# A change to a kernel

A Trainium2 kernel in raw Bass. Each change is traced through the code before it is run; then its result is given, and at the end why.

## The inputs

From the reference program:

~~~python
D_MODEL = 1024
BATCH = 1
SEQ = 256
DEPTH = 2
HEAD_DIM = 64
ROPE_THETA = 500000.0
ROPE_FRAC = 4
EPS = 1e-6
Q_BLOCK = 128
A_WIDTH = D_MODEL // 2
A_GROUPS = 4
A_GDIM = A_WIDTH // A_GROUPS
A_CHUNK = 128
B_HEADS = 8
B_QK_DIM = 32
B_V_DIM = 2 * B_QK_DIM
B_WIDTH = B_HEADS * B_V_DIM
C_WIDTH = D_MODEL // 2
C_KERNEL = 31
D_HEADS = 8
D_KV_GROUPS = 2
D_WIDTH = D_HEADS * HEAD_DIM
CMP_BLOCK = 32
CMP_STRIDE = 16
CMP_HIDDEN = 2 * HEAD_DIM
SLC_BLOCK = 64
SLC_TOPK = 16
WINDOW = 512
MEM_TOKENS = 256
M_HEADS = 4
M_WIDTH = M_HEADS * HEAD_DIM
MIX_WIDTH = A_WIDTH + B_WIDTH + M_WIDTH
EVEN_SPLITS = (A_WIDTH, A_WIDTH, A_WIDTH,
               2 * B_HEADS * B_QK_DIM, 2 * B_HEADS * B_QK_DIM, B_WIDTH, B_WIDTH,
               M_WIDTH, M_WIDTH)
ODD_SPLITS = (C_WIDTH, C_WIDTH, C_WIDTH,
              D_WIDTH, 6 * D_KV_GROUPS * HEAD_DIM, 3 * D_HEADS, D_WIDTH,
              M_WIDTH, M_WIDTH)
EVEN_IN = sum(EVEN_SPLITS)
ODD_IN = sum(ODD_SPLITS)
D_RNN = D_MODEL
def setup_inputs(seed=0):
    out = dict(first_inputs(seed))
    for name, value in second_inputs(seed + 1).items():
        if name != "x":
            out[name + "_2"] = value
    return out
def setup_inputs(seed=0):
    import zlib
    import numpy as np
    out = dict(_drawn_inputs(seed))
    spreads = {}
    factors = {'mem_norm': 7.841,
     'l0_a_vnorm': 4.243,
     'l0_b_qnorm': 2.963,
     'l0_b_knorm': 2.703,
     'l0_b_lk1': 2.986,
     'l0_b_lq2': 8.0,
     'l0_b_subln': 3.196,
     'l0_m_qnorm': 8.0,
     'l0_m_knorm': 8.0,
     'l1_c_conv_b': 3.689,
     'l1_c_norm': 3.106,
     'l1_d_qnorm': 7.143,
     'l1_d_knorm': 7.319,
     'l1_d_cmp_pos_k': 8.0,
     'l1_d_cmp_pos_v': 8.0,
     'l1_m_qnorm': 8.0,
     'l1_m_knorm': 8.0,
     'norm_mix_g_2': 2.896,
     'norm_ffn_g_2': 3.319,
     'lru_ba_2': 8.0,
     'lru_bx_2': 5.959,
     'kv_ada_b_2': 6.417,
     'kv_norm_g_2': 8.0,
     'mla_kv_latent_g_2': 8.0,
     'mla_q_latent_g_2': 8.0,
     'final_g_2': 2.812}
    for name, (base, spread) in spreads.items():
        noise = np.random.default_rng([zlib.crc32(name.encode()), seed]).standard_normal(out[name].shape)
        drawn = base * np.exp(spread * noise) if base else spread * noise
        out[name] = __import__('jax').numpy.asarray(drawn.astype(out[name].dtype))
    for name, factor in factors.items():
        out[name] = (out[name] * factor).astype(out[name].dtype)
    return out
~~~

## The kernel

This version passes the check below. Parts that the changes do not touch are left out, as marked.

~~~python
import math
from contextlib import ExitStack
import numpy as np
import concourse.bass as bass
from concourse import mybir
F32 = mybir.dt.float32
F32R = mybir.dt.float32r
I32 = mybir.dt.int32
U32 = mybir.dt.uint32
ALU = mybir.AluOpType
ACT = mybir.ActivationFunctionType
AX = mybir.AxisListType
P = 128
S = 256
NT = S // P
# ... lines 16 to 19 left out
TINY = 1.1754944e-38
B_HEADS, B_DK, B_DV = 8, 32, 64
M_HEADS, HD = 4, 64
# ... lines 23 to 33 left out
MLA_HEADS, QK_NOPE, QK_ROPE, V_HEAD = 16, 64, 32, 64
QK = QK_NOPE + QK_ROPE
# ... lines 36 to 54 left out
        inv = (np.float32(ROPE_THETA) ** (-np.arange(half, dtype=np.float32) / half)).astype(np.float32)
# ... lines 56 to 66 left out
    def __call__(self, ins, sem=None, wait=True):
        sem = self.own if sem is None else sem
# ... lines 69 to 74 left out
def build(nc, I, out, upto=99):
# ... lines 76 to 79 left out
    def sem(name):
        of_stage.append(nc.alloc_semaphore(name))
        return of_stage[-1]
# ... lines 83 to 98 left out
    def place(name, shape, dt=F32, size=None):
# ... lines 100 to 108 left out
    ident = place("ident", [P, P])
# ... lines 110 to 112 left out
    X = place("x_res", [P, NT, D])
# ... lines 114 to 120 left out
    HT = place("h_t", [P, KD, S])
# ... lines 122 to 127 left out
    for name, rows in VECTORS:
# ... lines 129 to 144 left out
        def __call__(self, name, shape, dt=F32):
# ... lines 146 to 150 left out
    zone = Zone()
    bank_pair = nc.alloc_psum_tensor("bank_pair", [P, 2, 512], F32)
    banks = [bank_pair[:, i, :] for i in range(2)] + [nc.alloc_psum_tensor(f"bank{i}", [P, 512], F32) for i in range(2, 8)]
    pe_order, act_order, dve_order, pool_order = (lasting(x) for x in ("pe_order", "act_order", "dve_order", "pool_order"))
# ... lines 155 to 167 left out
    def wide(w, k, total, groups=2, width=512):
# ... lines 169 to 240 left out
        for _ in range(n):
# ... lines 242 to 254 left out
        steps, loads, steps_planned = 0, 0, 0
        total = 2 * EARLY_TILES
# ... lines 257 to 285 left out
        owners.extend(owner(i, t) for i, _, _, _, t in todo)
        m0 = modulation.steps
        plan = mod_steps if type(mod_steps) is list else [mod_steps] * len(todo)
        before = lambda j: m0 + sum(plan[:max(j, 0)])
# ... lines 290 to 416 left out
        zone.at = mark
    def project_rows(name, rows, order, evac, normed_at, gains=None, gated=False, ready=None, at_act=None, at_dve=None,
                     at_pe=None, mod_steps=(0, 0), plain=0):
# ... lines 420 to 436 left out
        turned, src_high, src_low, w_high, w_low, used = (
            sem(f"rows{n}_{x}") for x in ("turned", "src_high", "src_low", "w_high", "w_low", "used"))
        slices = [(i, m) for i in range(len(ps)) for m in range(K)]
        plan = [mod_steps[i] * (m + 1) // K - mod_steps[i] * m // K for i, m in slices]
        at_act, at_dve, at_pe, ready = at_act or {}, at_dve or {}, at_pe or {}, ready or {}
# ... lines 442 to 574 left out
        zone.at = mark
# ... lines 576 to 702 left out
        v0 = small[0] + 16 * len(loads)
# ... lines 704 to 737 left out
    def group_norms(f, eng, ss, todo, mean_done, root_done, sq):
        p = todo[0][0].shape[0]
        at, c = [], 0
        for src, _, _, _ in todo:
# ... lines 742 to 744 left out
        for i in range(len(todo) + 2):
            if i < len(todo):
                src, _, _, d = todo[i]
                G = src.shape[1]
# ... lines 749 to 753 left out
                squared = f(nc.vector.tensor_tensor(view, src, src, ALU.mult), wait=False)
# ... lines 755 to 761 left out
            if i >= 2:
                d = todo[i - 2][3]
                means = ss[0:p, 0, at[i - 2]]
                eng.wait_ge(dve_order, summed_last[i - 2])
# ... lines 766 to 768 left out
        eng.wait_ge(dve_order, counts[dve_order.num])
        inverse_root(f, ss[0:p, 0, 0:c], ss[0:p, 1, 0:c], ss[0:p, 2, 0:c], mean_done, root_done, eng)
        scaled = None
        for i in range(len(todo) + 1):
            now = None
            if i < len(todo):
                src, dst, _, d = todo[i]
                G = src.shape[1]
                now = f(nc.vector.tensor_tensor(dst, src, ss[0:p, 1, at[i]].unsqueeze(2).broadcast_to([p, G, d]), ALU.mult),
                        wait=False)
            if i >= 1:
                src, dst, gain, d = todo[i - 1]
                G = src.shape[1]
                if len(gain.shape) == 2:
                    gain = gain[0:p].unsqueeze(1).broadcast_to([p, G, d])
                eng.wait_ge(dve_order, scaled)
# ... lines 785 to 791 left out
    def ropes(f, eng, todo, half, tmp):
        before = None
        room = tmp.shape[1] // 2
        used = [0, 0]
        for i in range(len(todo) + 1):
            now = None
            if i < len(todo):
                x, cos, sin = todo[i]
                p, G, _ = x.shape
                assert 4 * G * half <= room
                c = cos.unsqueeze(1).broadcast_to([p, G, half])
                s = sin.unsqueeze(1).broadcast_to([p, G, half])
                o = (i % 2) * room
                v = [tmp[0:p, o + a * G * half:o + (a + 1) * G * half].rearrange("p (g h) -> p g h", h=half) for a in range(4)]
                x1, x2 = x[:, :, 0:half], x[:, :, half:2 * half]
                if i >= 2:
                    eng.wait_ge(dve_order, used[i % 2])
                for out, a, b in ((v[0], x1, c), (v[1], x2, s), (v[2], x1, s), (v[3], x2, c)):
                    products = f(nc.vector.tensor_tensor(out, a, b, ALU.mult), wait=False)
                now = (x1, x2, v, products)
            if before is not None:
                x1, x2, v, products = before
                eng.wait_ge(dve_order, products)
# ... lines 815 to 951 stand in the diff
            return
        v0 = small[0] + 16 * len(loads)
        with StageBlock() as block:
            @block.sync
            def _(sp):
                load_small(sp, loads)
                if prefetch_to is not None:
                    load_panels(sp, prefetch_to)
            if act_body:
                @block.scalar
                def _(act):
                    if loads or early:
                        act.wait_ge(small_loaded, v0)
                    act_body(act_f.on(act), act)
            if dve_body:
                @block.vector
                def _(dve):
                    if loads or early:
                        dve.wait_ge(small_loaded, v0)
                    dve_body(dve_f.on(dve), dve)
            if pool_body:
                @block.gpsimd
                def _(pool):
                    if loads or early:
                        pool.wait_ge(small_loaded, v0)
                    pool_body(pool_f.on(pool), pool)
            if pe_body:
                @block.tensor
                def _(pe):
                    if loads or early:
                        pe.wait_ge(small_loaded, v0)
                    pe_body(pe_f.on(pe), pe)
    causal = zone("causal_mask", [P, S])
# ... lines 985 to 998 left out
    MKT = zone("mem_k_t", [P, 2, 2, S])
    MV = zone("mem_v", [P, 2, NT, 256])
    keep_first = zone.at
    ss = zone("sums", [P, 3, 80])
    P0 = zone("even_in", [P, NT, EVEN_IN])
# ... lines 1004 to 1226 left out
    def ranges_evac(dst, ranges, width):
        def evac(f, who, i, t, bank, free):
# ... lines 1229 to 1231 left out
            for j, (a, b, fn) in enumerate(parts):
                last = j == len(parts) - 1
                if who == "v":
                    ins = nc.vector.tensor_copy(dst[:, t, a:b], bank[:, a - c0:b - c0])
                else:
                    ins = nc.scalar.activation(dst[:, t, a:b], bank[:, a - c0:b - c0], FUNCS[fn])
                f(ins, free if last else None, wait=False)
# ... lines 1239 to 1242 left out
            n = min(512, width - c0)
            return "v" if all(fn == "copy" for a, b, fn in ranges if max(a, c0) < min(b, c0 + n)) else "a"
        return owner
# ... lines 1246 to 1256 stand in the diff
            if gate is None:
                f(nc.vector.tensor_tensor(xs, bank[:, :], xs, ALU.add), free)
            else:
                tmp = gate[1][:, 0:512]
                f(nc.vector.tensor_tensor(tmp, bank[:, :], gate[0][:, i * 512:(i + 1) * 512], ALU.mult), free)
# ... lines 1262 to 1264 left out
    zone.at = behind_rows
    mix = zone("mix", [P, NT, MIX])
    bg = zone("b_gains", [P, 2, B_DK])
    mg = zone("m_qgain", [P, HD])
    rp = zone("rope4", [P, NT, 8])
    lamv = zone("lambda_vecs", [P, 4, B_DK])
    subln = zone("b_subln", [P, B_DV])
# ... lines 1272 to 1274 left out
    lam = zone("lambda", [P, 4])
    QT = zone("b_q_t", [P, 2 * B_HEADS, S])
# ... lines 1277 to 1282 left out
    KT = lambda b, n: P0[:, 0:n, 1536 + b * P:1536 + (b + 1) * P]
    MQT = lambda h, t: P0[:, t, 2048 + h * P:2048 + (h + 1) * P]
# ... lines 1285 to 1289 left out
    def even_input():
# ... lines 1291 to 1304 left out
        mem_squared, mem_mean, mem_root, mem_normed, mem_turned, mem_copied = (
            sem(f"even_mem_{x}") for x in ("squared", "mean", "root", "normed", "turned", "copied"))
        mem_k, mem_sq = (P0[:, :, c:c + 512] for c in (MEM_K, MEM_SQ))
        slices = [(i, k) for i in range(NP) for k in range(KD)]
        room = HT[:, :, :].rearrange("p k s -> p (k s)")
        batches = []
        c = 0
        for panels_of in (((0, 1536, 512, bg[:, 0, :], B_DK), (1, 2048, 512, bg[:, 1, :], B_DK)),
                          ((2, 512, 512, vgain[:, :], P), (3, 3584, 256, mg[:, :], HD))):
            batch, o = [], 0
            for i, a, w, gain, d in panels_of:
                for t in range(NT):
                    G = w // d
# ... lines 1318 to 1333 left out
        def dve_work(f, dve):
            def ready():
# ... lines 1336 to 1435 left out
        with StageBlock() as block:
# ... lines 1437 to 1553 left out
            def _(act):
# ... lines 1555 to 1575 left out
                def copy_mem():
                    for l in range(2):
                        act.wait_ge(mem_turned, l + 1)
                        nc.scalar.activation(MKT[:, l, :, :].rearrange("p b s -> p (b s)"), banks[4 + l][:, :], ACT.Copy,
                                             scale=C("mem_k_gain", l)).then_inc(mem_copied, 1)
# ... lines 1581 to 1605 left out
                for q, (i, k) in enumerate(slices):
# ... lines 1607 to 1609 left out
                    if q == max(15, at["lambda"] + 1):
                        act.wait_ge(lam_prod, 2)
                        nc.scalar.activation(lam[:, 0:2], lam[:, 0:2], ACT.Exp).then_inc(lam_exp, 1)
# ... lines 1613 to 1621 left out
                    if i == 0:
                        nc.scalar.activation(HTH[:, k, :], HT[:, k, :], ACT.Copy).then_inc(src_high, 1)
# ... lines 1624 to 1651 left out
            def _(pool):
                nc.gpsimd.memset(QT[:, :, :], 0.0).then_inc(cleared_q, 1)
                pool.wait_ge(small_loaded, v0)
                nc.gpsimd.affine_select(out=wst[:, :, :], in_=wst[:, :, :], compare_op=ALU.is_ge, fill=0.0, base=0,
                                        pattern=[[0, A_GROUPS], [1, P]], channel_multiplier=-1).then_inc(masked, 1)
                pool.wait_ge(qk_turned, 4)
                for t in range(NT):
# ... lines 1659 to 1675 stand in the diff
        heads = lambda a: a.rearrange("p t (h d) -> p t h d", d=B_DV)
        b_rows, b_gate = mix[:, :, 512:1024], P0[:, :, 3072:3584]
# ... lines 1678 to 1684 left out
        def dve_gate(f, dve):
            gain = subln[:, :].unsqueeze(1).broadcast_to([P, B_HEADS, B_DV])
            for t in range(NT):
                g = b_gate[:, t, :].rearrange("p (h d) -> p h d", d=B_DV)
                f(v.scalar_tensor_tensor(g, g, 1.0 - LAM_INIT, gain, ALU.mult, ALU.mult), wait=False)
        def dve_memory(f, dve):
            f(v.tensor_tensor(mix[:, :, 1024:1280], mix[:, :, 1024:1280], P0[:, :, 3840:4096], ALU.mult), rows_m, wait=False)
            dve.wait_ge(squared, 1)
            f(v.tensor_reduce(ss[:, 0, 0:groups], sq[:, :].rearrange("p (g d) -> p g d", d=B_DV), AX.X, ALU.add))
# ... lines 1694 to 1701 left out
        zone.at = subln_end
        return project_rows("even_out", lambda k, t: mix[:, t, k * P:(k + 1) * P], MIX_ORDER, add_to_x(), ODD_ROWS_AT,
                     ready={4: (rows_m, 1), 6: (rows_b, 1)}, at_act={0: act_squares, 1: lambda act: sqrt_table(), 3: act_root},
# ... lines 1705 to 1707 left out
    zone.at = keep_first
    ss = zone("sums", [P, 3, 80])
    P1 = zone("odd_in", [P, NT, ODD_IN])
    mix = zone("mix", [P, NT, MIX])
# ... lines 1712 to 1731 left out
    CT = conv_tile("conv_in_t", [P, C_BLOCKS, PAD + S])
    CY = conv_tile("conv_out_t", [P, C_BLOCKS, S])
# ... lines 1734 to 1736 left out
    DQT = zone("d_q_t", [P, D_HEADS, S])
    KDT = zone("d_k_t", [P, 2, S])
    MQT = zone("m_q_t", [P, M_HEADS, S])
# ... lines 1740 to 1749 left out
    RT = zone("cmp_raw_t", [P, 2, D_GROUPS, S])
# ... lines 1751 to 1754 left out
    room = zone("square_room", [P, 1536])
    K_SLC, K_WIN, M_Q = 2304, 2560, 3352
    dq = lambda h: DQT[:, 2 * (h % 4) + h // 4, :]
    def odd_input():
# ... lines 1759 to 1775 left out
        turned_act, turned_dve, _, turn_ahead, turn_behind = turned_rows(odd_rows, [(HT, C("l1_norm", 0, 8), None)])
# ... lines 1777 to 1780 left out
        with StageBlock() as block:
# ... lines 1782 to 1962 left out
            def _(dve):
# ... lines 1964 to 2031 left out
                for a, w, _, _, _ in rows_of:
                    G = w // HD
# ... lines 2034 to 2049 left out
                f(v.tensor_reduce(ss[0:N_CMP, 0, C_COL:C_COL + 2], room[0:N_CMP, 512:512 + P].rearrange("p (g d) -> p g d", d=HD),
                                  AX.X, ALU.add), wait=False)
# ... lines 2052 to 2080 left out
            def _(pool):
# ... lines 2082 to 2087 left out
                for T in (DQT[:, :, :], MQT[:, :, :], PC[:, :, :, :]):
                    f(nc.gpsimd.memset(T, 0.0))
                f(nc.gpsimd.memset(own_rows[:, :], 1.0))
                f(nc.gpsimd.affine_select(out=own_rows[:, :], in_=own_rows[:, :], compare_op=ALU.is_ge, fill=0.0, base=0,
                                          pattern=[[-CMP_STRIDE, D_HEADS]], channel_multiplier=1))
                f(nc.gpsimd.affine_select(out=own_rows[:, :], in_=own_rows[:, :], compare_op=ALU.is_ge, fill=0.0,
# ... lines 2094 to 2110 stand in the diff
    cscores = cbank[:, :].rearrange("p (t x) -> p t x", t=NT)
    def cmp_att_pe(pe, i):
        if i == 0:
            for t in range(NT):
                for h in range(D_HEADS):
                    c = h * CMP_STRIDE
# ... lines 2117 to 2141 stand in the diff
    def scores_of(t):
        return cscores[:, t, 0:D_HEADS * CMP_STRIDE].rearrange("p (h n) -> p h n", h=D_HEADS)[:, :, 0:N_CMP]
    def cmp_att_dve(f, dve, i):
        per_key = lambda x: x.unsqueeze(2).broadcast_to([P, D_HEADS, N_CMP])
        probs = [PC[:, t, :, 0:N_CMP] for t in range(NT)]
        if i == 1:
# ... lines 2148 to 2152 left out
            dve.wait_ge(dve_order, n)
            n = f(nc.vector.tensor_reduce(cst[:, 0, :, :].rearrange("p t h -> p (t h)"),
                                          PC[:, :, :, 0:N_CMP].rearrange("p t h n -> p (t h) n"), AX.X, ALU.max, negate=True))
# ... lines 2156 to 2162 stand in the diff
                                      PC[:, :, :, 0:N_CMP].rearrange("p t h n -> p (t h) n"), AX.X, ALU.add))
            f(nc.vector.tensor_scalar(total, total, TINY, None, ALU.max))
            f(nc.vector.reciprocal(inv, total))
# ... lines 2166 to 2183 stand in the diff
        def work(f):
            f(nc.vector.tensor_tensor(MOD[:, a:b], MOD[:, a:b], C("ada_b_2", a, b - a), ALU.add))
            for i, scale, gain in jobs:
                f(nc.vector.scalar_tensor_tensor(GM[:, i, :], scale, 1.0, gain, ALU.add, ALU.mult), wait=False)
        return work
    sh1, sc1, g1, sh2, sc2, g2 = mods(0)
    def odd_output():
# ... lines 2191 to 2193 left out
        cols = slice(40, 40 + NT)
        junk = CT[:, :, :].rearrange("p b s -> p (b s)")
        def act_squares(act):
            for t in range(NT):
                nc.scalar.activation(junk[:, 512 * t:512 * t + 512], CN[:, t, :], ACT.Square,
                                     accum_out=ss[:, 0, 40 + t:41 + t]).then_inc(squared, 1)
# ... lines 2200 to 2206 left out
        def dve_gated(f, dve):
            f(v.tensor_tensor(mix[:, :, 768:1024], mix[:, :, 768:1024], P1[:, :, 3096:3352], ALU.mult), rows_d, wait=False)
# ... lines 2209 to 2217 left out
        def dve_conv(f, dve):
            for t in range(NT):
                dve.wait_ge(gated, t + 1)
                f(v.tensor_tensor(mix[:, t, 0:512], CN[:, t, :], P1[:, t, 1024:1536], ALU.mult), rows_c, wait=False)
        zone.at = odd_mix_end
        return project_rows("odd_out", lambda k, t: mix[:, t, k * P:(k + 1) * P], (8, 9, 4, 5, 6, 7, 0, 1, 2, 3), add_to_x(),
                     LRU_ROWS_AT, gains=gain_work([(0, sc1, C("norm_mix_g_2", 0, 8))], 0, 16),
                     ready={4: (rows_d, 1), 6: (rows_c, NT)},
# ... lines 2226 to 2228 left out
    zone.at = WORK
# ... lines 2230 to 2257 left out
        zone.at = mark
    LP = CONV_WIDTH - 1
    RC = zone("rec_in_t", [P, KD, LP + S])
    GT = zone("gate_t", [P, KD, S])
    XC = zone("conv_t", [P, KD, S])
# ... lines 2263 to 2276 left out
        rec, gel, outs, pg = pn["lru_rec"], pn["lru_gelu"], pn["lru_out"], pn["lru_gates"][0]
# ... lines 2278 to 2293 left out
        turned_act, turned_dve, _, turn_ahead, turn_behind = turned_rows(lru_rows, [(HT, GM[:, 0, :], sh1)])
# ... lines 2295 to 2516 left out
        zone.at = WORK
        zone.limit = WORK_END - SLOT
        H = PEER_HEADS
        QT = zone("peer_q_t", [P, 2, 2, S])
# ... lines 2521 to 2554 left out
                sem(f"peer{l}_{x}") for x in ("scored", "scores_copied", "keys_done", "pairs",
                                              "decoded", "shifted", "exped", "h_high"))
# ... lines 2557 to 2574 left out
                    def score(h):
                        g = h
                        if h == 0:
                            pe.wait_ge(small_loaded, keys_loaded)
                        pe.wait_ge(acc_free["a"], owners[:g0 + g + 1].count("a"))
                        if g >= 2:
                            pe.wait_ge(sc_ready, g - 1)
                        for i in range(2):
                            for t in range(NT):
                                c = (i * NT + t) * P
                                last = nc.tensor.matmul(banks[4 + g % 2][:, c:c + P], QT[:, g % 2, i, t * P:(t + 1) * P],
                                                        SKT[:, 2 * g + i, :], start=True, stop=True)
                        last.then_inc(scored, 1)
# ... lines 2588 to 2804 left out
        def ring(name, shape, dt=F32):
# ... lines 2806 to 3002 left out
            def rows(b):
                return slice(b * P, (b + 1) * P) if type(b) is int else bass.ds(b * P, P)
# ... lines 3005 to 3253 left out
        zone.at = WORK
        return XN
    zone.at = WORK
    HKV = zone("h_kv_t", [P, KD, S])
    latent_start = zone.at
    next_sh1, next_sc1, _, _, next_sc2, _ = mods(48)
    def latent_gains(f):
        f(nc.vector.tensor_tensor(MOD[:, 48:112], MOD[:, 48:112], C("ada_b_2", 48, 64), ALU.add))
        for i, scale, gain in ((2, next_sc1, C("norm_mix_g_2", 8, 8)), (3, next_sc2, C("norm_ffn_g_2", 8, 8)),
                               (4, MOD[:, 104:112], C("kv_norm_g_2", 0, 8))):
# ... lines 3264 to 3267 left out
    zone.at = latent_start
# ... lines 3269 to 3274 left out
    VN = zone("v_rows", [P, NT, D])
# ... lines 3276 to 3285 left out
    pmask = zone("pos_mask", [P, NT, S])
# ... lines 3287 to 3290 left out
    QTM = zone("q_heads_t", [QK, MLA_HEADS, S])
    KTM = zone("k_heads_t", [QK, MLA_HEADS, S])
    ROPE_HEADS = ((0, 8), (8, 16))
    def latent_input():
# ... lines 3295 to 3305 left out
        turned_act, turned_dve, _, turn_ahead, turn_behind = turned_rows(
            latent_rows, [(HKV, GM[:, 4, :], MOD[:, 96:104]), (HT, GM[:, 2, :], sh1)])
# ... lines 3308 to 3313 left out
        with StageBlock() as block:
# ... lines 3315 to 3322 left out
                def rows(g, lhs, w, n):
                    wait_acc_free(pe, g)
                    K = w.shape[1]
                    for k in range(K):
                        if g == gd:
                            turn_ahead(pe, k)
                        last = nc.tensor.matmul(acc_bank(g)[:, 0:n], lhs(k), w[:, k, :], start=(k == 0), stop=(k == K - 1))
                        if g == gd:
                            turn_behind(pe, k)
                    last.then_inc(acc_ready, 1)
# ... lines 3333 to 3451 left out
            def _(dve):
# ... lines 3453 to 3455 left out
                def ready():
                    dve.wait_ge(dve_order, counts[dve_order.num])
                def norm(T, n, cols, gain, squares, mean, root, normed):
                    f(v.scalar_tensor_tensor(sq[:, 512:512 + n], T[:, 1, 0:n], 1.0, T[:, 1, 0:n], ALU.mult, ALU.mult,
                                             accum_out=ss[:, 0, cols.start + 1:cols.stop]))
# ... lines 3461 to 3482 left out
                dve.wait_ge(small_loaded, v0)
# ... lines 3484 to 3505 left out
                for t in range(NT):
                    f(v.tensor_scalar(pmask[:, t, :], posrf[:, :], posf[:, t:t + 1], NEG, ALU.is_gt, ALU.mult), wait=False)
                for m in (1, 3):
                    pairs_out(dve, "v", gkv + m, KTM, m)
                for c in range(2):
                    rows_out(dve, "v", gkv + 5 + 2 * c, VN[:, 1, 512 * c:512 * c + 512], 512)
# ... lines 3512 to 3516 left out
                pairs_out(dve, "v", gu + 3, QTM, 1)
                rope_out(dve, "v", 0)
                rope_out(dve, "v", 1)
# ... lines 3520 to 3529 stand in the diff
        zone.at = WORK
        parts_end = zone.at + 2 * KD * S * 4 + 4 * 2 * 512 * 4 + 2 * S * 4
        diag = nc.alloc_sbuf_tensor_at("latent_gate_diag", [P, KD, P], F32, offset=parts_end)
        ones = nc.alloc_sbuf_tensor_at("latent_ones", [P, P], F32, offset=parts_end + KD * P * 4)
        def dve_diag(f, dve):
            f(v.memset(ones[:, :], 1.0), wait=False)
            f(v.tensor_tensor(diag[:, :, :], ident[:, :].unsqueeze(1).broadcast_to([P, KD, P]),
# ... lines 3537 to 3567 left out
def vector_columns(vectors):
    gains = [np.asarray(vectors[f"l{l}_m_knorm"]) for l in range(2) for _ in range(2)]
    vectors = {**vectors, "mem_k_gain": np.concatenate(gains)}
    rows = np.concatenate([np.asarray(vectors[name], dtype=np.float32).reshape(-1, P) for name, _ in VECTORS])
    tiles = (len(rows) + P - 1) // P
# ... lines 3573 to 3609 left out
~~~

## The check

Each version is built for the chip and then run in the instruction-level simulator with its race detector on. The run must end, and the outputs must be finite and agree with the reference within bounds. A version can fail by a data race, a semaphore race, a deadlock, NaN or inf, wrong values, a read of memory that it has not written, or a refusal by the build. The simulator fills memory that was never written with NaN and refuses most reads of bytes that still belong to an earlier tile.

## Change 1, to the kernel above

~~~diff
--- before.py
+++ after.py
@@ -815,137 +815,155 @@
                 f(nc.vector.tensor_tensor(x1, v[0], v[1], ALU.subtract), wait=False)
                 used[(i - 1) % 2] = f(nc.vector.tensor_tensor(x2, v[2], v[3], ALU.add), wait=i == len(todo))
             before = now
-    def attention(units, score_banks=(0, 1, 6, 7), beside=None):
+    def attention(steps, score_banks=(0, 1, 6, 7), beside=None):
         if not stage():
             return
         mark = zone.at
         n = Stage.count
-        room = HT[:, :, :]
-        s_sb, p_sb = ([room[:, 4 * x + y, :] for y in range(4)] for x in range(2))
         s_bank = [banks[x] for x in score_banks]
         SB = len(s_bank)
         also = beside or {}
-        pt_sb = [zone("probs_t", [P, NT, P]) for _ in range(2)]
-        st = zone("softmax_stats", [P, 8, 4])
-        scored, maxed, exped, turned, pt_ready, pv_done, out_done, s_taken = (
-            sem(f"att{n}_{x}") for x in ("scored", "maxed", "exped", "turned", "pt_ready", "pv_done", "out_done", "s_taken"))
-        N = len(units)
-        tiles = lambda u: [(k, min(P, u["nk"] - k * P)) for k in range((u["nk"] + P - 1) // P)]
+        pt_sb = [zone("probs_t", [P, 4, P]) for _ in range(2)]
+        st = zone("softmax_stats", [P, 4, 8])
+        neg_max, total, inv, ratio = (st[:, x, :] for x in range(4))
+        scored, maxed, exped, joined, turned, pt_ready, pv_done, out_done = (
+            sem(f"att{n}_{x}") for x in ("scored", "maxed", "exped", "joined", "turned", "pt_ready", "pv_done", "out_done"))
+        N = len(steps)
+        any_joined = any(w["lam"] is not None for w in steps)
+        TURN, VALUE = (2, 3) if any_joined else (1, 2)
+        OUT = VALUE + 1
+        rows = lambda w: 1 if w["lam"] is not None else 2
+        outs_by = [sum(rows(w) for w in steps[:s + 1]) for s in range(N)]
+        joined_by = [sum(w["lam"] is not None for w in steps[:s + 1]) for s in range(N)]
+        slot = lambda s, x: HT[:, (2 * s + x) % 8, :]
         with StageBlock() as block:
             @block.tensor
             def _(pe):
-                for i in range(N + 4):
+                for s in range(N + VALUE):
                     if "pe" in also:
-                        also["pe"](pe, i)
-                    if i < N:
-                        u = units[i]
-                        if i >= SB:
-                            pe.wait_ge(s_taken, i - SB + 1)
-                        nc.tensor.matmul(s_bank[i % SB][:, 0:u["nk"]], u["qT"], u["kT"], start=True, stop=True)\
-                            .then_inc(scored, 1)
-                    if 3 <= i <= N + 2:
-                        j, u = i - 3, units[i - 3]
-                        pe.wait_ge(exped, j + 1)
+                        also["pe"](pe, s)
+                    if s < N:
+                        w = steps[s]
+                        if s >= SB:
+                            pe.wait_ge(maxed, 2 * (s - SB) + 2)
+                        for x in range(2):
+                            last = nc.tensor.matmul(s_bank[s % SB][:, x * S:x * S + w["nk"]], w["qT"][x], w["kT"][x],
+                                                    start=True, stop=True)
+                        last.then_inc(scored, 1)
+                    if 0 <= s - TURN < N:
+                        j, w = s - TURN, steps[s - TURN]
+                        if w["lam"] is not None:
+                            pe.wait_ge(joined, joined_by[j])
+                        else:
+                            pe.wait_ge(exped, 2 * j + 2)
                         if j >= 2:
                             pe.wait_ge(pt_ready, j - 1)
-                        for k, m in tiles(u):
-                            last = nc.tensor.transpose(banks[2 + j % 2][0:m, k * P:(k + 1) * P],
-                                                       p_sb[j % 4][:, k * P:k * P + m], ident[:, :])
+                        tiles = w["nk"] // P
+                        for x in range(rows(w)):
+                            for k in range(tiles):
+                                c = (x * tiles + k) * P
+                                last = nc.tensor.transpose(banks[2 + j % 2][:, c:c + P], slot(j, x)[:, k * P:(k + 1) * P],
+                                                           ident[:, :])
                         last.then_inc(turned, 1)
-                    if i >= 4:
-                        j, u = i - 4, units[i - 4]
+                    if s >= VALUE:
+                        j, w = s - VALUE, steps[s - VALUE]
                         pe.wait_ge(pt_ready, j + 1)
                         if j >= 2:
-                            pe.wait_ge(out_done, j - 1)
-                        tl = tiles(u)
-                        for k, m in tl:
-                            last = nc.tensor.matmul(banks[4 + j % 2][:, 0:u["v"][0].shape[1]], pt_sb[j % 2][0:m, k, :],
-                                                    u["v"][k], start=(k == 0), stop=(k == len(tl) - 1))
+                            pe.wait_ge(out_done, outs_by[j - 2])
+                        tiles = w["nk"] // P
+                        for x in range(rows(w)):
+                            for k in range(tiles):
+                                last = nc.tensor.matmul(banks[4 + j % 2][:, x * HD:(x + 1) * HD], pt_sb[j % 2][:, x * tiles + k, :],
+                                                        w["v"][x][k], start=(k == 0), stop=(k == tiles - 1))
                         last.then_inc(pv_done, 1)
             @block.scalar
             def _(act):
                 f = act_f.on(act)
-                for i in range(N + 1):
+                for s in range(N + TURN):
                     if "act" in also:
-                        also["act"](f, act, i)
-                    if i < N:
-                        u = units[i]
-                        act.wait_ge(maxed, i + 1)
-                        if i >= 4:
-                            act.wait_ge(turned, i - 3)
-                        f(nc.scalar.activation(p_sb[i % 4][:, 0:u["nk"]], s_sb[i % 4][:, 0:u["nk"]], ACT.Exp,
-                                               bias=st[:, i % 8, 0:1], accum_out=st[:, i % 8, 1:2]), exped, wait=False)
-                    if i >= 1:
-                        j, u = i - 1, units[i - 1]
+                        also["act"](f, act, s)
+                    if s < N:
+                        w = steps[s]
+                        for x in range(2):
+                            u = 2 * s + x
+                            act.wait_ge(maxed, u + 1)
+                            e = slot(s, x)[:, 0:w["nk"]]
+                            f(nc.scalar.activation(e, e, ACT.Exp, bias=neg_max[:, u % 8:u % 8 + 1], scale=-1.0,
+                                                   accum_out=total[:, u % 8:u % 8 + 1]), exped, wait=False)
+                    if s >= TURN:
+                        j, w = s - TURN, steps[s - TURN]
                         act.wait_ge(turned, j + 1)
                         if j >= 2:
                             act.wait_ge(pv_done, j - 1)
-                        m = min(P, u["nk"])
-                        w = len(tiles(u)) * P
-                        f(nc.scalar.activation(pt_sb[j % 2][0:m, :, :].rearrange("p a b -> p (a b)")[:, 0:w],
-                                               banks[2 + j % 2][0:m, 0:w], ACT.Copy), pt_ready, wait=False)
+                        c = rows(w) * w["nk"]
+                        f(nc.scalar.activation(pt_sb[j % 2][:, :, :].rearrange("p a b -> p (a b)")[:, 0:c],
+                                               banks[2 + j % 2][:, 0:c], ACT.Copy), pt_ready, wait=False)
             @block.vector
             def _(dve):
                 f = dve_f.on(dve)
                 inverted = {}
-                for i in range(N + 5):
-                    if "dve" in also:
-                        also["dve"](f, dve, i)
-                    if i < N:
-                        u = units[i]
-                        nk = u["nk"]
-                        s = s_sb[i % 4][:, 0:nk]
-                        dve.wait_ge(scored, i + 1)
-                        if i >= 4:
-                            dve.wait_ge(exped, i - 3)
-                        if u["mask"] is None:
-                            ins = nc.vector.tensor_scalar(s, s_bank[i % SB][:, 0:nk], u["scale"], None, ALU.mult)
-                        else:
-                            ins = nc.vector.scalar_tensor_tensor(s, s_bank[i % SB][:, 0:nk], u["scale"], u["mask"],
-                                                                 ALU.mult, ALU.add)
-                        f(ins, s_taken, wait=False)
-                    if 1 <= i <= N:
-                        m, u = i - 1, units[i - 1]
-                        dve.wait_ge(s_taken, m + 1)
-                        ins = nc.vector.tensor_reduce(st[:, m % 8, 0:1], s_sb[m % 4][:, 0:u["nk"]], AX.X, ALU.max, negate=True)
-                        if u["guard"]:
-                            low = f(ins, wait=False)
-                        else:
-                            f(ins, maxed, wait=False)
-                    if i >= 3 and i - 3 < N:
-                        r, u = i - 3, units[i - 3]
-                        dve.wait_ge(exped, r + 1)
-                        total, inv = st[:, r % 8, 1:2], st[:, r % 8, 2:3]
-                        if u["guard"]:
-                            f(nc.vector.tensor_scalar(total, total, TINY, None, ALU.max))
-                        new_inverse = f(nc.vector.reciprocal(inv, total), wait=False)
-                    else:
-                        new_inverse = None
-                    if 1 <= i <= N and units[i - 1]["guard"]:
-                        neg_max = st[:, (i - 1) % 8, 0:1]
-                        dve.wait_ge(dve_order, low)
-                        f(nc.vector.tensor_scalar(neg_max, neg_max, 1e29, None, ALU.min), maxed, wait=False)
-                    if i >= 4 and i - 4 < N and units[i - 4]["coef"] is not None:
-                        c, u = i - 4, units[i - 4]
-                        inv = st[:, c % 8, 2:3]
-                        dve.wait_ge(dve_order, inverted[c])
-                        inverted[c] = f(nc.vector.tensor_tensor(inv, inv, u["coef"], ALU.mult), wait=False)
-                    if i >= 5:
-                        j, u = i - 5, units[i - 5]
+                outs = [0]
+                def score(s, x):
+                    w, u = steps[s], 2 * s + x
+                    if x == 0:
+                        dve.wait_ge(scored, s + 1)
+                        if s >= 4:
+                            dve.wait_ge(turned, s - 3)
+                    got, out = s_bank[s % SB][:, x * S:x * S + w["nk"]], slot(s, x)[:, 0:w["nk"]]
+                    mask = w["mask"][x] if type(w["mask"]) is list else w["mask"]
+                    if mask is None:
+                        got, out = (a.rearrange("p (a b) -> p a b", b=P) for a in (got, out))
+                        mask = causal[:, 0:P].unsqueeze(1).broadcast_to([P, w["nk"] // P, P])
+                    f(nc.vector.tensor_tensor_reduce(out, got, mask, scale=-w["scale"], scalar=3.0e38, op0=ALU.add, op1=ALU.min,
+                                                     accum_out=neg_max[:, u % 8:u % 8 + 1]), maxed, wait=False)
+                def out(j, x):
+                    w, u = steps[j], 2 * j + x
+                    if x == 0:
                         dve.wait_ge(dve_order, inverted[j])
                         dve.wait_ge(pv_done, j + 1)
-                        inv = st[:, j % 8, 2:3]
-                        bank = banks[4 + j % 2][:, 0:u["v"][0].shape[1]]
-                        if u["add"]:
-                            dve.wait_ge(out_done, j)
-                            ins = nc.vector.scalar_tensor_tensor(u["out"], bank, inv, u["out"], ALU.mult, ALU.add)
-                        else:
-                            ins = nc.vector.tensor_scalar(u["out"], bank, inv, None, ALU.mult)
-                        f(ins, out_done, wait=False)
-                    if new_inverse is not None:
-                        inverted[i - 3] = new_inverse
+                    got, by = banks[4 + j % 2][:, x * HD:(x + 1) * HD], inv[:, u % 8:u % 8 + 1]
+                    if w["add"][x]:
+                        dve.wait_ge(out_done, outs[0])
+                        ins = nc.vector.scalar_tensor_tensor(w["out"][x], got, by, w["out"][x], ALU.mult, ALU.add)
+                    else:
+                        ins = nc.vector.tensor_scalar(w["out"][x], got, by, None, ALU.mult)
+                    f(ins, out_done, wait=False)
+                    outs[0] += 1
+                for s in range(N + OUT):
+                    if "dve" in also:
+                        also["dve"](f, dve, s)
+                    if s < N:
+                        score(s, 0)
+                    r = s - 1
+                    now = steps[r] if 0 <= r < N else None
+                    j = s - OUT
+                    pair = slice(2 * r % 8, 2 * r % 8 + 2)
+                    if now is not None:
+                        dve.wait_ge(exped, 2 * r + 2)
+                        inverted[r] = f(nc.vector.reciprocal(inv[:, pair], total[:, pair]), wait=False)
+                    if j >= 0:
+                        out(j, 0)
+                    if now is not None and now["lam"] is not None:
+                        a = 2 * r % 8
+                        dve.wait_ge(dve_order, inverted[r])
+                        ready = f(nc.vector.scalar_tensor_tensor(ratio[:, a:a + 1], total[:, a:a + 1], now["lam"], inv[:, a + 1:a + 2],
+                                                                 ALU.mult, ALU.mult), wait=False)
+                    if now is not None and now["coef"] is not None:
+                        o, coef = now["coef"]
+                        part = slice(2 * r % 8 + o, 2 * r % 8 + 2)
+                        dve.wait_ge(dve_order, inverted[r])
+                        inverted[r] = f(nc.vector.tensor_tensor(inv[:, part], inv[:, part], coef, ALU.mult), wait=False)
+                    if s < N:
+                        score(s, 1)
+                    if now is not None and now["lam"] is not None:
+                        a = 2 * r % 8
+                        e0, e1 = (slot(r, x)[:, 0:now["nk"]] for x in range(2))
+                        dve.wait_ge(dve_order, ready)
+                        f(nc.vector.scalar_tensor_tensor(e0, e1, ratio[:, a:a + 1], e0, ALU.mult, ALU.add), joined, wait=False)
+                    if j >= 0 and rows(steps[j]) == 2:
+                        out(j, 1)
                     if "gate" in also:
-                        also["gate"](f, dve, i, out_done)
+                        also["gate"](f, dve, s, out_done)
         zone.at = mark
     def elementwise(dve_body=None, act_body=None, loads=(), pool_body=None, pe_body=None, prefetch_to=None, early=False):
         if not stage():
@@ -1246,11 +1264,11 @@
     def spread(T, b, t, n):
         w = P // n
         return [(T[j * w:(j + 1) * w, n * b + j, t * P:(t + 1) * P], j * w, (j + 1) * w) for j in range(n)]
-    def memory_units(l, qt, outs):
-        return [dict(qT=qt(h, t), kT=MKT[:, l, h // 2, :], nk=S,
-                     v=[MV[:, l, k, h * HD:(h + 1) * HD] for k in range(NT)], scale=HD ** -0.5, mask=None,
-                     coef=None, out=outs[:, t, h * HD:(h + 1) * HD], add=False, guard=False)
-                for h in range(M_HEADS) for t in range(NT)]
+    def memory_steps(l, qt, outs):
+        return [dict(qT=[qt(h, t) for t in range(NT)], kT=[MKT[:, l, h // 2, :]] * 2, nk=S,
+                     v=[[MV[:, l, k, h * HD:(h + 1) * HD] for k in range(NT)]] * 2, scale=HD ** -0.5, mask=None,
+                     coef=None, lam=None, out=[outs[:, t, h * HD:(h + 1) * HD] for t in range(NT)], add=(False, False))
+                for h in range(M_HEADS)]
     def add_to_x(gate=None):
         def evac(f, who, i, t, bank, free, x_done=None):
             xs = X[:, t, i * 512:(i + 1) * 512]
@@ -1659,17 +1677,17 @@
                     nc.gpsimd.memset(P0[:, t, 2048:2560], 0.0).then_inc(cleared_mq, 1)
         zone.at = mark
     even_input()
-    units = []
+    steps = []
     for h in range(B_HEADS):
-        for m in range(2):
-            for t in range(NT):
-                g = 2 * h + m
-                nk = (t + 1) * P
-                units.append(dict(qT=QT[:, g, t * P:(t + 1) * P], kT=KT(g // 4, t + 1), nk=nk,
-                                  v=[P0[:, k, 2560 + h * B_DV:2560 + (h + 1) * B_DV] for k in range(t + 1)],
-                                  scale=B_DK ** -0.5, mask=causal[:, S - nk:S], coef=lam[:, 2:3] if m else None,
-                                  out=mix[:, t, 512 + h * B_DV:512 + (h + 1) * B_DV], add=bool(m), guard=False))
-    attention(units + memory_units(0, MQT, mix[:, :, 1024:1280]))
+        for t in range(NT):
+            nk = (t + 1) * P
+            steps.append(dict(qT=[QT[:, 2 * h + m, t * P:(t + 1) * P] for m in range(2)],
+                              kT=[KT((2 * h + m) // 4, t + 1) for m in range(2)], nk=nk,
+                              v=[[P0[:, k, 2560 + h * B_DV:2560 + (h + 1) * B_DV] for k in range(t + 1)]] * 2,
+                              scale=B_DK ** -0.5, mask=causal[:, S - nk:S], lam=lam[:, 2:3], coef=None,
+                              add=(False, False),
+                              out=[mix[:, t, 512 + h * B_DV:512 + (h + 1) * B_DV]] * 2))
+    attention(steps + memory_steps(0, MQT, mix[:, :, 1024:1280]))
     def even_output():
         squared, mean_done, root_done, rows_b, rows_m = (
             sem(f"even_out_{x}") for x in ("squared", "mean", "root", "rows_b", "rows_memory"))
@@ -2094,17 +2112,16 @@
                                           base=CMP_STRIDE - 1, pattern=[[CMP_STRIDE, D_HEADS]], channel_multiplier=-1), cleared_d)
     odd_input()
     zone.at = cmp_mark
-    units = memory_units(1, lambda h, t: MQT[:, h, t * P:(t + 1) * P], mix[:, :, 1024:1280])
+    steps = memory_steps(1, lambda h, t: MQT[:, h, t * P:(t + 1) * P], mix[:, :, 1024:1280])
     for h in range(D_HEADS):
         g = h // (D_HEADS // D_GROUPS)
         for t in range(NT):
             nk = (t + 1) * P
-            for j, (i, v0) in enumerate(((0, 2432), (1, 2688))):
-                units.append(dict(qT=dq(h)[:, t * P:(t + 1) * P], scale=HD ** -0.5,
-                                  out=mix[:, t, 512 + h * HD:512 + (h + 1) * HD], kT=KDT[:, i, 0:nk], nk=nk,
-                                  v=[P1[:, k, v0 + g * HD:v0 + (g + 1) * HD] for k in range(t + 1)],
-                                  mask=causal[:, S - nk:S], coef=P1[:, t, 2817 + 3 * h + j:2818 + 3 * h + j],
-                                  add=True, guard=False))
+            steps.append(dict(qT=[dq(h)[:, t * P:(t + 1) * P]] * 2, kT=[KDT[:, i, 0:nk] for i in range(2)], nk=nk,
+                              v=[[P1[:, k, v0 + g * HD:v0 + (g + 1) * HD] for k in range(t + 1)] for v0 in (2432, 2688)],
+                              scale=HD ** -0.5, mask=causal[:, S - nk:S], lam=None,
+                              coef=(0, P1[:, t, 2817 + 3 * h:2819 + 3 * h]), add=(True, True),
+                              out=[mix[:, t, 512 + h * HD:512 + (h + 1) * HD]] * 2))
     cmp_scored, cmp_shifted, cmp_exped, cmp_weighed, cmp_turned, cmp_copied, cmp_out, cmp_stored = (
         sem(f"cmp_{x}") for x in ("scored", "shifted", "exped", "weighed", "turned", "copied", "out", "stored"))
     cbank = banks[7]
@@ -2117,25 +2134,25 @@
                     last = nc.tensor.matmul(cscores[:, t, c:c + P], dq(h)[:, t * P:(t + 1) * P], KCT[:, :], start=True,
                                             stop=True, skip_group_check=True)
             last.then_inc(cmp_scored, 1)
-        if i == 6:
+        if i == 3:
             pe.wait_ge(cmp_weighed, NT)
             for t in range(NT):
                 last = nc.tensor.transpose(cbank[:, t * P:(t + 1) * P], PC[:, t, :, :].rearrange("p h n -> p (h n)"),
                                            ident[:, :])
             last.then_inc(cmp_turned, 1)
-        if i in (10, 12):
-            t = (i - 10) // 2
+        if i in (5, 6):
+            t = i - 5
             pe.wait_ge(cmp_copied, 1)
             if t:
                 pe.wait_ge(cmp_stored, t)
             nc.tensor.matmul(cbank[:, :], PCT[:, t, :], VB[:, :, :].rearrange("p h d -> p (h d)"), start=True, stop=True)\
                 .then_inc(cmp_out, 1)
     def cmp_att_act(f, act, i):
-        if i == 2:
+        if i == 1:
             for t in range(NT):
                 act.wait_ge(cmp_shifted, t + 1)
                 f(nc.scalar.activation(PC[:, t, :, 0:N_CMP], PC[:, t, :, 0:N_CMP], ACT.Exp), cmp_exped, wait=False)
-        if i == 8:
+        if i == 4:
             act.wait_ge(cmp_turned, 1)
             f(nc.scalar.activation(PCT[:, :, :].rearrange("p t q -> p (t q)"), cbank[:, 0:NT * P], ACT.Copy), cmp_copied,
               wait=False)
@@ -2156,7 +2173,7 @@
             f(nc.vector.tensor_scalar(cst[:, 0, :, :], cst[:, 0, :, :], 1e29, None, ALU.min))
             for t in range(NT):
                 f(nc.vector.tensor_tensor(probs[t], probs[t], per_key(cst[:, 0, t, :]), ALU.add), cmp_shifted, wait=False)
-        if i == 4:
+        if i == 2:
             dve.wait_ge(cmp_exped, NT)
             total, inv = cst[:, 0, :, :], cst[:, 1, :, :]
             f(nc.vector.tensor_reduce(total.rearrange("p t h -> p (t h)"),
@@ -2166,18 +2183,18 @@
             f(nc.vector.tensor_tensor(inv, inv, P1[:, :, 2816:2816 + 3 * D_HEADS:3], ALU.mult))
             for t in range(NT):
                 f(nc.vector.tensor_tensor(probs[t], probs[t], per_key(cst[:, 1, t, :]), ALU.mult), cmp_weighed, wait=False)
-        if i in (11, 13):
-            t = (i - 11) // 2
+        if i in (5, 6):
+            t = i - 5
             dve.wait_ge(cmp_out, t + 1)
             f(nc.vector.tensor_copy(mix[:, t, 512:1024], cbank[:, :]), cmp_stored)
     def gate_rows(f, dve, i, out_done):
-        if i == 30:
+        if i == 15:
             dve.wait_ge(out_done, 8)
             f(nc.vector.tensor_tensor(mix[:, :, 1024:1280], mix[:, :, 1024:1280], P1[:, :, 3608:3864], ALU.mult), wait=False)
-        if i == 32:
+        if i == 16:
             dve.wait_ge(out_done, 24)
             f(nc.vector.tensor_tensor(mix[:, :, 512:768], mix[:, :, 512:768], P1[:, :, 2840:3096], ALU.mult), wait=False)
-    attention(units, score_banks=(0, 1, 6), beside=dict(pe=cmp_att_pe, act=cmp_att_act, dve=cmp_att_dve, gate=gate_rows))
+    attention(steps, score_banks=(0, 1, 6), beside=dict(pe=cmp_att_pe, act=cmp_att_act, dve=cmp_att_dve, gate=gate_rows))
     def mods(base):
         return [MOD[:, base + 8 * i:base + 8 * i + 8] for i in range(6)]
     def gain_work(jobs, a, b):
@@ -3520,10 +3537,11 @@
                 pairs_out(dve, "v", gu + 5, QTM, 3, rows=(1,))
     latent_input()
     AO = QN[:, :, :, :].rearrange("p t h d -> p (t h d)")[:, 0:NT * D].rearrange("p (t n) -> p t n", t=NT)
-    attention([dict(qT=QTM[:, h, t * P:(t + 1) * P], kT=KTM[:, h, :], nk=S,
-                    v=[VN[:, k, h * V_HEAD:(h + 1) * V_HEAD] for k in range(NT)], scale=QK ** -0.5,
-                    mask=pmask[:, t, :], coef=None, out=AO[:, t, h * V_HEAD:(h + 1) * V_HEAD], add=False, guard=False)
-               for h in range(MLA_HEADS) for t in range(NT)])
+    attention([dict(qT=[QTM[:, h, t * P:(t + 1) * P] for t in range(NT)], kT=[KTM[:, h, :]] * 2, nk=S,
+                    v=[[VN[:, k, h * V_HEAD:(h + 1) * V_HEAD] for k in range(NT)]] * 2, scale=QK ** -0.5,
+                    mask=[pmask[:, t, :] for t in range(NT)], coef=None, lam=None,
+                    out=[AO[:, t, h * V_HEAD:(h + 1) * V_HEAD] for t in range(NT)], add=(False, False))
+               for h in range(MLA_HEADS)])
     def latent_output():
         diag_ready, row_ready, row_stored = (sem(f"latent_out_{x}") for x in ("diag_ready", "row_ready", "row_stored"))
         v = nc.vector
~~~

### Trace

1. The diff, hunk by hunk.
 - `attention`: units become steps of two score rows (x = 0, 1) sharing one score bank. Score, mask and row minimum become one `tensor_tensor_reduce`. `HT` holds 8 slots `(2*s+x)%8`, `pt_sb` grows to `[P, 4, P]`, and `st` becomes `[P, 4, 8]`. Semaphore `s_taken` goes and `joined` comes.
 - `memory_steps`: pairs the two t tiles of one head.
 - Even steps: pair the two maps of a head with `lam`, joined before the values.
 - Odd steps: pair selected and window branches with a two-column `coef`.
 - `cmp_att_*` and `gate_rows`: step numbers only. They touch bank 7, PC, PCT, cst and mix.
 - Latent steps: pair the t tiles, with a list of two masks.

2. Arithmetic of `score`. The call is `tensor_tensor_reduce(out, got, mask, scale=-w["scale"], scalar=3.0e38, op0=ALU.add, op1=ALU.min, accum_out=...)`. With scale applied to the op0 result and scalar as seed, out = -scale·(score+mask), and the minimum is -max. `ACT.Exp` with `scale=-1.0` and `bias=neg_max` then gives exp(s - max), matching the Trainium skill's ScalarE formula func(scale·in+bias). The mask is now multiplied by the scale. A finite large negative mask stays large: 1e30·0.177 is below 3e38. The Trainium skill does not say how this instruction orders its scale; the unchanged negative masks fit only the reading above.

3. Does `mask is None` add anything? It uses `causal[:, 0:P]`. A second query tile uses `causal[:, 0:S]` and sees every key of the first 128, so those columns must be zero; a first tile uses columns 128:256. Broadcast to `[P, 2, P]`, this matches the rearranged got and out. It closes. One input is PSUM and one SBUF, which the engine permits.

4. PSUM shapes. Scores use x·256 plus at most 256 columns, so 512 fp32, one bank. Each matmul has start and stop, so the second clearing bits harms no open group. Transposes fill (x·tiles+k)·128, at most 512 columns. Values use columns x·64, and group x=0 has stopped before x=1 starts. `pt_sb` index x·tiles+k is at most 3. These close.

5. Slots of HT, first reuse. Step 4 takes slots 0 and 1 after `dve.wait_ge(turned, s - 3)`, that is turned >= 1. Transpose 0 waited for `exped` 2 or `joined` 1, and the joined op itself follows exped 2. So the exps, the bias reads and the reads of e1 are over. The score bank waits `maxed >= 2*(s-SB)+2`, both reductions of the old step. It closes.

6. Joined arithmetic. ratio = total0·lam·inv1; e0 becomes e1·ratio+e0; the output is inv0 times that: p0·V + lam·p1·V, as before, since both maps share v. `ready` is waited before the join and `inverted[r]` before ratio. It closes.

7. Could the reciprocal overwrite inv while an earlier output reads it? Slots repeat after four steps. With OUT = 3, DVE step j+5 first waits scored j+6. PE issues that score after value j+2, which waited for `outs_by[j]`. This covers out(j).
 With OUT = 4 that chain reaches only out(j-1). Out(j,0) is issued in step j+4 before score(j+4,1), whose maxed releases the second exp, whose exped 2(j+4)+2 is waited before the reciprocal. VectorE is strict FIFO by the Trainium skill. `ranges_evac` likewise signals `free if last else None` for several reads. The late out(j,1) with OUT = 4 belongs only to memory steps 16..19, and step 20 does not exist. It closes.

8. total is rewritten by the exps of step s. Its readers at step s-4 are the reciprocal and, in the even case, ratio. In joined steps turned s-3 implies joined, after both. With OUT = 3, out(s-4,0) waited `inverted[s-4]` in step s-1, before score(s,0). Unjoined even steps have no successor four later. It closes.

9. Deadlock in the joined pipeline, N = 20. DVE step 0 issues maxed 1, 2; ACT exps 0; PE scores 1. DVE step 1 joins step 0; PE step 2 transposes 0; ACT step 2 copies; PE step 3 does value 0; DVE step 4 outputs 0. A middle trip, PE step 10: score 10 needs maxed 14 (DVE step 6), transpose 8 needs joined 9 (DVE step 9), value 7 needs outs_by[5] (DVE step 9). DVE step 9 needs scored 10 from PE step 9 and pv_done 6 from PE step 8. Last: PE step 22 does value 19, DVE step 23 outputs it. No cycle.

10. Odd schedule with bank 7. PE 0 scores; DVE 1 shifts; ACT 1 exps; DVE 2 weighs; PE 3 transposes; ACT 4 copies; PE 5 multiplies; DVE 5 copies; PE 6 waits cmp_stored 1; DVE 6 copies. DVE 2 needs only ACT 1, and ACT 1 needs DVE 1's opening block. PE 3 is blocked until DVE 2, which needs scored 3 only after weighing, already issued by PE 2. PE 4's value 2 waits out_done 2 from DVE 3, whose scored 4 comes from PE 3. Every bank 7 handover is behind a wait. It closes.

11. Odd additions. mix columns 512:1024 are stored in steps 5 and 6 with f's default wait. The first adding step is j = 4, output in step 7. Each add waits `out_done >= outs[0]`, including x=0 of the same step. `coef` columns 2817+3h and 2818+3h match the former j = 0, 1. The in-place multiplication waits `inverted[r]`, and out waits its new value.

12. Gates. At step 15, out_done 8 covers four memory steps times two. At step 16, 24 covers steps 4..11, heads 0..3, columns 512:768; step 11 was issued in step 14. Both counts are reachable, and later outputs lie elsewhere.

13. Latent: `pmask[:, t, :]` per row through the list test; scores use 96 rows; value slices keep their addresses. N = 16 with OUT = 3 is covered by steps 7 and 8.

14. Space. `pt_sb` grows from 2·1024 to 2·2048 bytes per partition, and `st` stays at 128. The limits of the zone and the tiles above cmp_mark are left out, so no total can be formed. Names: `memory_steps` replaces every printed `memory_units`, and `guard` and `s_taken` have no printed readers left.

15. No fault was found. The riskiest access is the reciprocal's write of inv in the joined version; `dve.wait_ge(exped, 2 * r + 2)` closes it through score(j+4,1). What remains is the unseen space and the fused instruction's semantics. The forecast is a pass.

Verdict before the run: it passes the check (chance of passing: 81 in 100).

### Result

The version passed the check. It also gave the right result on a Trainium2 chip.

## Why change 1 passed

A near version failed with a data race:

~~~text
PsumBankConflict: PSUM bank conflict (core 0): DVE READ(bank_pair) and the earlier PE WRITE(bank_pair) both use PSUM bank 0, partitions 0-31, and nothing orders them: the earlier instruction is PE instruction #546 and engine DVE is only synchronized with PE instructions through #545.
Prior Instruction I-1765 :  PE Matmult out=[dt.float32@bank_pair_set+256:[[1024, 128], [1, 128]]] in=[dt.float32@even_in_6_74_set+1536:[[8192, 128], [1, 128]], dt.float32@b_q_t_19_568_set+256:[[4096, 128], [1, 128]]] start_tensor_calc=True stop_tensor_calc=True tile_size=(128, 128) tile_position=(0, 0)  update:S[att3_scored]++1
[cut]
~~~

From that version to this one:

~~~diff
--- before.py
+++ after.py
@@ -848,6 +848,7 @@
                             pe.wait_ge(maxed, 2 * (s - SB) + 2)
                         for x in range(2):
-                            nc.tensor.matmul(s_bank[s % SB][:, x * S:x * S + w["nk"]], w["qT"][x], w["kT"][x],
-                                             start=True, stop=True).then_inc(scored, 1)
+                            last = nc.tensor.matmul(s_bank[s % SB][:, x * S:x * S + w["nk"]], w["qT"][x], w["kT"][x],
+                                                    start=True, stop=True)
+                        last.then_inc(scored, 1)
                     if 0 <= s - TURN < N:
                         j, w = s - TURN, steps[s - TURN]
@@ -905,7 +906,8 @@
                 def score(s, x):
                     w, u = steps[s], 2 * s + x
-                    dve.wait_ge(scored, u + 1)
-                    if s >= 4 and x == 0:
-                        dve.wait_ge(turned, s - 3)
+                    if x == 0:
+                        dve.wait_ge(scored, s + 1)
+                        if s >= 4:
+                            dve.wait_ge(turned, s - 3)
                     got, out = s_bank[s % SB][:, x * S:x * S + w["nk"]], slot(s, x)[:, 0:w["nk"]]
                     mask = w["mask"][x] if type(w["mask"]) is list else w["mask"]
~~~

The place most exposed is the score bank that now holds two rows: x = 0 at columns 0 up and x = 1 at `x * S` = 256 up. `last.then_inc(scored, 1)` stands after the x loop, and `score(s, 0)` waits `scored, s + 1`. DVE therefore reads neither half until both matmuls have finished. In the other direction PE waits `maxed, 2 * (s - SB) + 2`, so both reductions are over before the bank is rewritten.

The near version put `then_inc(scored, 1)` on each matmul, and DVE waited `u + 1`. With x = 0 it waited only for `2 * s + 1`, the first matmul, and read columns from 0 while PE could still be writing the second half. The message names that write: `bank_pair_set+256`, PE instruction #546, with DVE synchronized only through #545, in bank 0.

The deciding rule is the Trainium skill's PSUM page: guard by bank and quadrant, not by address, since disjoint columns of one bank collide too. The message applies the same rule. By that page the near version would also collide on a chip where the accesses overlap; not run there. The version here ran correctly on one.

The trace in hindsight. The forecast was right. Every conclusion of the trace holds, but one argument in step 7 is too wide: with OUT = 3 the chain through `scored` fails for j = N - 5, because DVE step N issues no score and so waits for none before its reciprocal. There the path that step 7 gives for OUT = 4 closes the case, since out(N - 5) is issued before score(N - 1, 1), whose `maxed` and `exped` precede that reciprocal. Steps 4, 5 and 9 check the layout of the score bank, its reuse after `maxed`, and the `scored` counts. None says that the one increment after both matmuls keeps DVE off the bank while PE writes its other half, which is what the near version lost. Step 15 ranked the rewrite of inv first instead. Step 2 guessed where `tensor_tensor_reduce` applies its scale, step 3 inferred zeros in unseen `causal` columns, and step 14 left the space total open. The passes settle the space and leave no sign of trouble from the first two.

To carry over. When a change packs two matmul outputs into one PSUM bank, check that the reader of the first output waits for the last matmul into that bank, or that the later matmul waits for that reader, because disjoint columns on the same partitions still collide.
